# A change to a kernel

A Trainium2 kernel in Tile. Each change is traced through the code before it is run; then its result is given, and at the end why.

## The inputs

From the reference program:

~~~python
D_MODEL = 2048
BATCH = 1
SEQ = 256
DEPTH = 2
DEC_BATCH = 8
DEC_SEQ = 8
PAST_LEN = 2048
PAGE_SIZE = 128
A_HEADS = 8
A_HEAD_DIM = D_MODEL // 16
A_WIDTH = A_HEADS * A_HEAD_DIM
MOBA_BLOCK = 256
MOBA_TOPK = 3
MOBA_Q_CHUNK = 32
REL_BUCKETS = 32
REL_MAX_DIST = 128
B_HEADS = 4
B_HEAD_DIM = D_MODEL // 8
B_WIDTH = B_HEADS * B_HEAD_DIM
MLSTM_CHUNK = 64
C_WIDTH = D_MODEL
CONV_K = 3
N_EVEN = (DEPTH + 1) // 2
N_ODD = DEPTH // 2
EVEN_SPLITS = (A_WIDTH,) * 4 + (B_WIDTH,) * 5 + (B_HEADS, B_HEADS)
EVEN_IN = sum(EVEN_SPLITS)
EVEN_MIX = A_WIDTH + B_WIDTH
ODD_IN = 4 * C_WIDTH
ALPHA = (2.0 * DEPTH) ** 0.25
BETA = (8.0 * DEPTH) ** -0.25
LN_EPS = 1e-5
kernel_name = 'moba_mlstm_shortconv_deepnorm_step'
~~~

The reference program's inputs, by name, type and shape:

~~~text
x_prompt: float32 [1, 256, 2048]
x_sample: float32 [8, 8, 2048]
cache_k: float32 [1, 160, 128, 8, 128]
cache_v: float32 [1, 160, 128, 8, 128]
page_table: int32 [8, 16]
state_C: float32 [1, 8, 4, 256, 256]
state_n: float32 [1, 8, 4, 256]
state_m: float32 [1, 8, 4]
state_conv: float32 [1, 8, 2, 2048]
w_in_even: float32 [1, 2048, 9224]
w_out_even: float32 [1, 2048, 2048]
mlstm_gate_bias: float32 [1, 8]
mlstm_norm_g: float32 [1, 1024]
rel_bias: float32 [8, 32]
w_in_odd: float32 [1, 2048, 8192]
w_out_odd: float32 [1, 2048, 2048]
conv_w: float32 [1, 3, 2048]
ln_g: float32 [2, 2048]
ln_b: float32 [2, 2048]
~~~

## The kernel

This version passes the check below. Parts that the changes do not touch are left out, as marked.

~~~python
import math
from contextlib import ExitStack
import concourse.bass as bass
import concourse.tile as tile
from concourse import mybir
from concourse._compat import with_exitstack
F32 = mybir.dt.float32
F32R = mybir.dt.float32r
I32 = mybir.dt.int32
AF = mybir.ActivationFunctionType
OP = mybir.AluOpType
AX = mybir.AxisListType
PSUM = bass.MemoryType.PSUM
DRAM = bass.MemoryType.DRAM
D = 2048
T = 256
NB = 8
NS = 8
N = T + NB * NS
KT = D // 128
AH = 8
BH = 4
DK = 256
NPG = 16
NPOOL = 160
NEG = -1e30
ALPHA = (2.0 * 2) ** 0.25
EPS = 1e-5
SCALE = 128 ** -0.5
EVEN_TILES = 73
N_TILES = EVEN_TILES + 16 + 64 + 16
C_ID, C_CM, C_SM, C_LT, C_OB, C_END = 0, 128, 256, 320, 384, 392
S_LG, S_LB, S_NG, S_CW, S_GB, S_M0, S_REL, S_HIST, S_END = 0, 32, 64, 72, 120, 122, 130, 138, 394
HOLD = "hold"
OUT_ORDER = [8, 9, 10, 11, 12, 13, 0, 1, 2, 3, 4, 5, 6, 7, 14, 15]
MLSTM_ORDER = ("h0", "h1", "g0", "h2", "g1", "h3", "g2", "g3")
TAIL = 4
SLACK = 0.3
LATE = 4.0
def _rev(ap, first, n):
    return bass.AP(tensor=ap.tensor, offset=ap.offset + first, ap=[list(ap.ap[0]), [-1, n]])
def _free(ap, off, dims):
    return bass.AP(tensor=ap.tensor, offset=ap.offset + off, ap=[list(ap.ap[0])] + [list(d) for d in dims])
class Plan:
    def __init__(self):
        self.pe = self.act = self.dve = self.dma = self.t = 0.0
    def spend(self, engine, cost):
        self.t = max(getattr(self, engine), self.t) + cost
        setattr(self, engine, self.t)
        self.t += 0.1
    def metered(self, engine, fn, fixed, rate):
        def call(out, *a, **k):
            n = max(math.prod(x.shape[1:]) for x in (out,) + a[:1] if hasattr(x, "shape"))
            self.spend(engine, fixed + rate * n)
            return fn(out, *a, **k)
        return call
class Metered:
    def __init__(self, plan, engine, obj, fixed, rate):
        self.__dict__.update(plan=plan, engine=engine, obj=obj, cost=(fixed, rate))
    def __getattr__(self, name):
        return self.plan.metered(self.engine, getattr(self.obj, name), *self.cost)
class Chain:
    def __init__(self, plan):
        self.plan = plan
        self.queue = []
        self.urgent = []
        self.done = set()
        self.names = set()
        self.held = False
        self.t = 0.0
    def add(self, name, gen):
        self.names.add(name)
        self.queue.append((name, gen, self.plan.t))
    def add_urgent(self, name, gen):
        self.urgent.append((name, gen, self.plan.t))
    def step(self, paced=False):
        while self.queue or self.urgent:
            if self.urgent and not self.held:
                self.queue[0:0] = self.urgent
                self.urgent = []
            name, gen, t = self.queue[0]
            t = max(t, self.t)
            if paced and (t > self.plan.pe + SLACK or self.plan.dve > self.plan.pe + LATE):
                return False
            self.plan.t = t
            try:
                self.held = next(gen) is HOLD
                self.t = self.plan.t
                return True
# ... lines 90 to 95 left out
    def until(self, name):
        while name not in self.done:
            assert self.queue or self.urgent, name
            self.step()
    def flush(self):
        while self.step():
            pass
@with_exitstack
def trunk_kernel(ctx, tc, x_in, kc, vc, pages, cst_in, seg_in, hot_in, small_in, c0_in, n0_in, w_in,
# ... lines 105 to 109 left out
    def mm(out, lhsT, rhs, **k):
        plan.spend("pe", math.prod(rhs.shape[1:]) * (4 if rhs.dtype == F32 else 1) / 2400)
        plan.t -= 0.1
        nc.tensor.matmul(out, lhsT=lhsT, rhs=rhs, **k)
    def transpose(out, in_, identity):
        plan.spend("pe", 0.11)
        plan.t -= 0.1
        nc.tensor.transpose(out, in_, identity)
    ctx.enter_context(tc.manual_schedule())
    pc = ctx.enter_context(tc.tile_pool(name="pc", bufs=1))
    px = ctx.enter_context(tc.tile_pool(name="px", bufs=1))
    st = ctx.enter_context(tc.tile_pool(name="st", bufs=1))
    ps = ctx.enter_context(tc.tile_pool(name="ps", bufs=1, space=PSUM))
    dr = ctx.enter_context(tc.tile_pool(name="dr", bufs=1, space=DRAM))
    def bank(tag, bufs, shape=(128, 512)):
        return ps.tile(list(shape), F32, name=tag, tag=tag, bufs=bufs)
# ... lines 126 to 130 left out
    cst = pc.tile([128, C_END], F32, name="cst")
    small = pc.tile([128, S_END], F32, name="small")
    pt = pc.tile([1, NB * NPG], I32, name="pt")
    eps = pc.tile([128, 1], F32, name="eps")
    ones = pc.tile([128, 128], F32, name="ones")
# ... lines 136 to 140 left out
    Xh = px.tile([128, KT, N], F32R, name="Xh")
    Xl = px.tile([128, KT, N], F32R, name="Xl")
    M = px.tile([128, KT, N], F32, name="M")
    def split(h, l, src):
        act(h, src, AF.Copy)
        dve.tensor_tensor(l, src, h.bitcast(F32), op=OP.subtract)
    items = []
    podd = {}
    LIN = "lin"
    class Lin:
        def __init__(self, ct, post, tag=LIN, x=None, n=N):
            self.ct, self.post, self.tag, self.x, self.n, self.ps = ct, post, tag, x or even_x, n, None
    def even_x(kt):
        return Xh[:, kt, :], Xl[:, kt, :]
    class Item:
        def __init__(self, load, pe, post=None, before=None, pre=None):
            self.load, self.pe, self.post = load, pe, post
            self.before, self.pre = before, pre
            self.group = 1
            self.parts = ()
    def lin_load(ct, half):
        def f(raw):
            nc.sync.dma_start(raw, w_in[ct, half])
        return f
    def lin_pe(lt, half):
        def f(hl, between):
            h, l = hl
            if half == 0:
                if f"post{lt.ct - 2}" in C.names:
                    C.until(f"post{lt.ct - 2}")
                lt.ps = lin_bank() if lt.tag == LIN else kv_bank()
            o = lt.ps[:, :lt.n]
            for k in range(8):
                kt = half * 8 + k
                c = slice(k * 128, k * 128 + 128)
                xh, xl = lt.x(kt)
# ... lines 177 to 182 left out
    def lin_items(lt):
        return [Item(lin_load(lt.ct, half), lin_pe(lt, half), (lambda lt=lt: lt.post(lt.ps[:, :lt.n])) if half else None)
                for half in range(2)]
    def group_items(lts, step):
        out = []
        for half in range(2):
            its = [Item(lin_load(lt.ct, half), None, (lambda lt=lt: lt.post(lt.ps[:, :N])) if half else None)
                   for lt in lts]
            def pe(hls, between, half=half):
                if half == 0:
                    for lt in lts:
                        lt.ps = lin_bank() if lt.tag == LIN else kv_bank()
                for k0 in range(0, 8, step):
                    for lt, (h, l) in zip(lts, hls):
                        for k in range(k0, k0 + step):
                            kt = half * 8 + k
                            c = slice(k * 128, k * 128 + 128)
                            o = lt.ps[:, :N]
# ... lines 201 to 203 left out
                            mm(o, lhsT=l[:, c], rhs=xh, start=False, stop=kt == KT - 1)
            its[0].group = len(lts)
            its[0].pe = pe
            out += its
        return out
    A, B, C = Chain(plan), Chain(plan), Chain(plan)
# ... lines 210 to 215 left out
    def x_load(g):
        nc.sync.dma_start(M[:, 4 * g:4 * g + 4, :], x_in[:, 4 * g:4 * g + 4, :])
    pa = tc.tile_pool(name="pa", bufs=1)
    pa_ = pa.__enter__()
    qs = pa_.tile([128, AH, 64], F32, name="qs")
    ks = pa_.tile([128, AH, 2, 64], F32R, name="ks")
    vs = pa_.tile([128, AH * 128], F32R, name="vs")
    qpad = [pa_.tile([128, AH, 128], F32R, name=f"qpad{i}") for i in range(2)]
    dt15 = pa_.tile([128, 136], F32, name="dt15")
    for q in qpad:
        nc.gpsimd.memset(q.bitcast(F32), 0.0)
    p1 = tc.tile_pool(name="p1", bufs=1)
    p1_ = p1.__enter__()
    qT = M[:, 8:16, 0:T]
    kT = p1_.tile([128, AH, N], F32, name="kT")
    vp = p1_.tile([128, 2, AH, 128], F32, name="vp")
    early = pa_.tile([128, 2048 + 128], F32, name="S", tag="S", bufs=2)
# ... lines 233 to 237 left out
    rel = dr.tile([8, 512], F32, name="rel")
    def bias_rows():
        r = b_bank()
        mm(r[:8, :512], lhsT=small[:32, S_REL:S_REL + 8], rhs=hot[:, :512], start=True, stop=True)
        yield HOLD
        row = early[:8, 1024:1536]
        dve.tensor_tensor(row, r[:8, :512], hot[:8, 512:1024], op=OP.add)
        nc.gpsimd.dma_start(rel, row)
        for b2 in range(2):
            nc.gpsimd.dma_start(dt15[64 * b2:64 * b2 + 64],
                                bass.AP(tensor=rel.tensor, offset=rel.offset + 120, ap=[[512, 8], [1, 8], [1, 136]]))
        yield
    B.add("bias", bias_rows())
    def post_q(h):
        def f(p):
            act(qT[:, h, :], p[:, :T], AF.Copy)
            dve.tensor_copy(qs[:, h, :], p[:, T:])
        return f
    k_seen = [0]
    def post_k(h):
        def f(p):
            act(kT[:, h, :], p, AF.Copy)
            act(ks[:, h, 0, :], p[:, T:], AF.Copy)
            dve.tensor_tensor(ks[:, h, 1, :], p[:, T:], ks[:, h, 0, :].bitcast(F32), op=OP.subtract)
            nc.gpsimd.dma_start(k_out[h], kT[:, h, :])
            k_seen[0] += 1
        return f
    def post_v(h):
        def f(p):
            if h >= 2:
                B.until(f"v{h - 2}")
            v = p1_.tile([128, N], F32, name="vstage", tag="vstage", bufs=2)
            act(v, p, AF.Copy)
            nc.gpsimd.dma_start(v_out[h], v)
            B.add(f"v{h}", v_natural(h, v))
        return f
    def v_natural(h, v):
        yield
        t = b_bank()
        transpose(t[:, 0:128], v[:, 0:128], ident)
        transpose(t[:, 128:256], v[:, 128:256], ident)
        transpose(t[:64, 256:384], v[:, 256:320], ident)
        yield HOLD
        c = slice(h * 128, h * 128 + 128)
        act(vp[:, :, h, :], t[:, :256].rearrange("p (j d) -> p j d", j=2), AF.Copy)
        act(vs[:64, c], t[:64, 256:384], AF.Copy)
        yield HOLD
        dve.tensor_tensor(vs[64:128, c], t[:64, 256:384], vs[:64, c].bitcast(F32), op=OP.subtract)
        yield
    def sigmoid(p, out, last=None):
        act(out, p, AF.Abs)
        act(out, out, AF.Exp, scale=-1.0)
        act(out, out, AF.Ln, bias=1.0)
        yield
        dve.scalar_tensor_tensor(out, p, 0.0, out, op0=OP.min, op1=OP.subtract)
        yield
        act(out if last is None else last, out, AF.Exp)
        yield
    def gate_tile():
        return podd["p"].tile([128, N], F32, name="sg", tag="sg", bufs=2) if podd else pa_.tile([128, N], F32, name="sg", tag="sg")
    def post_ga(h):
        def g(p):
            sg = gate_tile()
            yield from sigmoid(p, sg)
            dve.tensor_tensor(M[:, h, :], p, sg, op=OP.mult)
            B.add(f"attn{h}", prompt_head(h))
        return lambda p: C.add(f"post{cga[h]}", g(p))
    def prompt_head(h):
        bt = p1_.tile([128, 256], F32, name="bt", tag="bt", bufs=2)
        nc.gpsimd.dma_start(bt, bass.AP(tensor=rel.tensor, offset=rel.offset + 512 * h, ap=[[1, 128], [1, 256]]))
        s = b_bank()
        mm(s[:, 0:128], lhsT=qT[:, h, 0:128], rhs=kT[:, h, 0:128], start=True, stop=True)
        mm(s[:, 128:384], lhsT=qT[:, h, 128:256], rhs=kT[:, h, 0:256], start=True, stop=True)
        yield HOLD
        S = p1_.tile([128, 384], F32, name="pS", tag="pS")
        st4 = p1_.tile([128, 8], F32, name="st4", tag="st4", bufs=2)
        dve.scalar_tensor_tensor(S[:, 0:128], s[:, 0:128], SCALE, _rev(bt, 127, 128), op0=OP.mult, op1=OP.add)
        dve.scalar_tensor_tensor(S[:, 128:384], s[:, 128:384], SCALE, _rev(bt, 255, 256), op0=OP.mult, op1=OP.add)
        dve.tensor_reduce(st4[:, 0:1], S[:, 0:128], axis=AX.X, op=OP.max, negate=True)
        dve.tensor_reduce(st4[:, 1:2], S[:, 128:384], axis=AX.X, op=OP.max, negate=True)
        yield
        act(S[:, 0:128], S[:, 0:128], AF.Exp, bias=st4[:, 0:1], accum_out=st4[:, 2:3])
        act(S[:, 128:384], S[:, 128:384], AF.Exp, bias=st4[:, 1:2], accum_out=st4[:, 3:4])
        yield
        dve.reciprocal(st4[:, 4:6], st4[:, 2:4])
        dve.tensor_scalar(S[:, 0:128], S[:, 0:128], st4[:, 4:5], None, op0=OP.mult)
        dve.tensor_scalar(S[:, 128:384], S[:, 128:384], st4[:, 5:6], None, op0=OP.mult)
        yield
        t = b_bank()
        for j in range(3):
            transpose(t[:, j * 128:j * 128 + 128], S[:, j * 128:j * 128 + 128], ident)
        yield HOLD
        P = p1_.tile([128, 384], F32, name="pP", tag="pP")
        act(P, t[:, :384], AF.Copy)
        yield
        o = b_bank()
        mm(o[:, 0:256], lhsT=vp[:, 0, h, :], rhs=P[:, 0:256], start=True, stop=False, skip_group_check=True)
        mm(o[:, 128:256], lhsT=vp[:, 1, h, :], rhs=P[:, 256:384], start=False, stop=True, skip_group_check=True)
        yield HOLD
        dve.tensor_tensor(M[:, h, 0:T], o[:, 0:256], M[:, h, 0:T], op=OP.mult)
        yield
    class Pair:
        pass
    pairs = [Pair() for _ in range(NB // 2)]
    def page(b, j):
        return nc.sync.value_load(pt[0:1, b * NPG + j:b * NPG + j + 1], min_val=0, max_val=NPOOL - 1)
    k_page = {}
    def k_load(b, blk, half):
        def f(raw):
            r = raw.rearrange("p (g f) -> p g f", g=2)
            if half == 0:
                k_page[b, blk] = [page(b, 2 * blk + j) for j in range(2)]
            for j, n in enumerate(k_page[b, blk]):
                nc.sync.dma_start(r[:, j, :], kc[bass.ds(n, 1), half].rearrange("o p f -> (o p) f"))
        return f
    def v_load(b, j):
        def f(raw):
            nc.sync.dma_start(raw, vc[bass.ds(page(b, j), 1)].rearrange("o p f -> (o p) f"))
        return f
    def k_start(p):
        pr = pairs[p]
        if p:
            A.until(f"own{p - 1}")
        pr.S = pa_.tile([128, 2048 + 128], F32, name="S", tag="S", bufs=2)
        pr.G = pa_.tile([128, 8], F32, name="G", tag="G", bufs=2)
        dve.memset(pr.S[:, 2048:2112], NEG)
        for b2 in range(2):
            b = 2 * p + b2
            src = qs[:, :, 8 * b:8 * b + 8]
            hi = _free(qpad[b2], 64 * b2, [[136, 8], [1, 8]])
            lo = _free(qpad[b2], 64 * (1 - b2), [[136, 8], [1, 8]])
            act(hi, src, AF.Copy)
            dve.tensor_tensor(lo, src, hi.bitcast(F32), op=OP.subtract)
    def k_own(p):
        pr = pairs[p]
        o = a_bank()
        for b2 in range(2):
            b = 2 * p + b2
            for h in range(AH):
                mm(o[:, 16 * b2:16 * b2 + 16], lhsT=qpad[b2][:, h, :], rhs=ks[:, h, :, 8 * b:8 * b + 8],
                   start=h == 0, stop=h == 7)
        yield HOLD
        t = pa_.tile([128, 32], F32, name="town", tag="town")
        for b2 in range(2):
            b = 2 * p + b2
            hi, lo = slice(64 * b2, 64 * b2 + 64), slice(64 - 64 * b2, 128 - 64 * b2)
            act(t[hi, 0:16], o[lo, 16 * b2:16 * b2 + 16], AF.Copy, scale=SCALE)
        yield HOLD
        for b2 in range(2):
            b = 2 * p + b2
            hi = slice(64 * b2, 64 * b2 + 64)
            c = slice(2048 + 8 * b, 2056 + 8 * b)
            dve.scalar_tensor_tensor(t[hi, 16:32], o[hi, 16 * b2:16 * b2 + 16], SCALE, t[hi, 0:16],
                                     op0=OP.mult, op1=OP.add)
            dve.tensor_tensor(t[hi, 0:8], t[hi, 16:24], t[hi, 24:32], op=OP.add)
            dve.tensor_tensor(pr.S[hi, c], t[hi, 0:8], _rev(dt15[hi], 7, 8), op=OP.add)
        yield
    def k_item(p, b2, blk, half):
        b = 2 * p + b2
        pr = pairs[p]
        def pe(hl, between):
            if half == 0:
                pr.kps[b2, blk] = kv_bank()
            kps = pr.kps[b2, blk]
            for j in range(4):
                h = 4 * half + j
                for n, part in enumerate(hl):
                    v = part.rearrange("p (g h k) -> p g h k", g=2, h=4)[:, :, j, :]
                    mm(kps[:, :256], lhsT=qpad[b2][:, h, :], rhs=v, start=half + j + n == 0,
                       stop=half == 1 and j == 3 and n == 1)
        def post():
            kps = pr.kps[b2, blk]
            hi, lo = slice(64 * b2, 64 * b2 + 64), slice(64 - 64 * b2, 128 - 64 * b2)
            t = pa_.tile([128, 256], F32, name="tk", tag="tk", bufs=2)
            act(t[hi], kps[lo, :256], AF.Copy, scale=SCALE)
            def add():
                dve.scalar_tensor_tensor(
                    pr.S[hi, blk * 256:blk * 256 + 256], kps[hi, :256], SCALE, t[hi],
                    op0=OP.mult, op1=OP.add, accum_out=pr.G[hi, blk:blk + 1])
                if b2 == 1 and blk == 7:
                    start_softmax(p)
            return add
        def pre():
            if (p, b2, blk, half) == (0, 1, 6, 0) or p and (b2, blk, half) == (0, 0, 0):
                assert k_seen[0] == AH
                A.add_urgent(f"own{p}", k_own(p))
        return Item(k_load(b, blk, half), pe, post if half else None, pre=pre)
    def start_softmax(p):
        A.add(f"softmax{p}", softmax(p))
    def softmax(p):
        pr = pairs[p]
        S, G = pr.S, pr.G
        dve.tensor_tensor(S[:, 1920:2048], S[:, 1920:2048], _rev(dt15, 135, 128), op=OP.add)
        w = pa_.tile([128, 64], F32, name="w", tag="w")
        w2 = pa_.tile([128, 64], F32, name="w2", tag="w2")
        r = pa_.tile([128, 64], F32, name="r", tag="r")
        wi = w.rearrange("p (i j) -> p i j", i=8)
        wi2 = w2.rearrange("p (i j) -> p i j", i=8)
        gj = G[:, None, :].to_broadcast([128, 8, 8])
        gi = G[:, :, None].to_broadcast([128, 8, 8])
        dve.tensor_tensor(wi, gj, gi, op=OP.is_gt)
        dve.tensor_tensor(wi2, gj, gi, op=OP.is_equal)
        dve.tensor_tensor(wi2, wi2, ltri, op=OP.mult)
        dve.tensor_tensor(w, w, w2, op=OP.add)
        dve.tensor_reduce(r[:, 0:8], wi, axis=AX.X, op=OP.add)
        dve.tensor_scalar(r[:, 8:16], r[:, 0:8], 2.5, NEG, op0=OP.is_ge, op1=OP.mult)
        yield
        dve.tensor_reduce(r[:, 16:20], S[:, :1024].rearrange("p (n k) -> p n k", n=4), axis=AX.X, op=OP.max)
        yield
        dve.tensor_reduce(r[:, 20:24], S[:, 1024:2048].rearrange("p (n k) -> p n k", n=4), axis=AX.X, op=OP.max)
        dve.tensor_reduce(r[:, 24:25], S[:, 2048:2112], axis=AX.X, op=OP.max)
        dve.tensor_tensor(r[:, 16:24], r[:, 16:24], r[:, 8:16], op=OP.add)
        dve.tensor_reduce(r[:, 25:26], r[:, 16:25], axis=AX.X, op=OP.max, negate=True)
        dve.tensor_scalar(r[:, 32:40], r[:, 8:16], r[:, 25:26], None, op0=OP.add)
        yield
        for n in range(4):
            act(S[:, n * 256:n * 256 + 256], S[:, n * 256:n * 256 + 256], AF.Exp, bias=r[:, 32 + n:33 + n],
                accum_out=r[:, 40 + n:41 + n])
        yield
        for n in range(4, 8):
            act(S[:, n * 256:n * 256 + 256], S[:, n * 256:n * 256 + 256], AF.Exp, bias=r[:, 32 + n:33 + n],
                accum_out=r[:, 40 + n:41 + n])
        act(S[:, 2048:2112], S[:, 2048:2112], AF.Exp, bias=r[:, 25:26], accum_out=r[:, 48:49])
        yield
        dve.tensor_reduce(r[:, 49:50], r[:, 40:49], axis=AX.X, op=OP.add)
        dve.reciprocal(r[:, 50:51], r[:, 49:50])
        dve.tensor_copy(S[:, 2112:2176], S[:, 2048:2112])
        pr.rinv = pa_.tile([128, 2], F32, name="rinv", tag="rinv", bufs=2)
        for b2 in range(2):
            for o in (0, 64):
                dve.tensor_copy(pr.rinv[o:o + 64, b2:b2 + 1], r[64 * b2:64 * b2 + 64, 50:51])
        yield
        for b2 in range(2):
            for g in range(4):
                yield from p_group(p, b2, g)
            t = a_bank()
            c = slice(64 * b2, 64 * b2 + 64)
            transpose(t[:, :64], S[c, 2048:2176], ident[c, c])
            yield HOLD
            PO = pa_.tile([128, 128], F32R, name="PO", tag="PO", bufs=2)
            act(PO[:, 0:64], t[:, :64], AF.Copy)
            yield HOLD
            dve.tensor_tensor(PO[:, 64:128], t[:, :64], PO[:, 0:64].bitcast(F32), op=OP.subtract)
            pr.PT[b2, 4] = PO
            A.done.add(f"pt{p}.{b2}.4")
            yield
    def p_group(p, b2, g):
        pr = pairs[p]
        while 4 * b2 + g >= pr.pv_done + 3:
            yield
        t = a_bank()
        rows = slice(64 * b2, 64 * b2 + 64)
        for j in range(4):
            c = (4 * g + j) * 128
            transpose(t[:, j * 64:j * 64 + 64], pr.S[rows, c:c + 128], ident[rows, rows])
        yield HOLD
        PT = pa_.tile([128, 4, 128], F32R, name="PT", tag="PT", bufs=3)
        tv = t[:, :256].rearrange("p (j c) -> p j c", c=64)
        act(PT[:, :, 0:64], tv, AF.Copy)
        yield HOLD
        dve.tensor_tensor(PT[:, :, 64:128], tv, PT[:, :, 0:64].bitcast(F32), op=OP.subtract)
        pr.PT[b2, g] = PT
        A.done.add(f"pt{p}.{b2}.{g}")
        yield
    def v_item(p, g, b2, j):
        b = 2 * p + b2
        pg = 4 * g + j
        pr = pairs[p]
        def pre():
            if pg == 15 and p + b2 == 0:
                C.until(f"post{cga[-1]}")
                B.until("v7")
            if pg == 0:
                pr.v[b2] = [kv_bank() for _ in range(2)]
            if j == 0:
                A.until(f"pt{p}.{b2}.{g}")
            if pg == 15:
                A.until(f"pt{p}.{b2}.4")
        def pe(hl, between):
            w = pr.PT[b2, g][:, j, :]
            for hf in range(2):
                for n, part in enumerate(hl):
                    mm(pr.v[b2][hf], lhsT=w, rhs=part[:, hf * 512:hf * 512 + 512], start=pg == 0 and n == 0, stop=False)
            if pg == 15:
                for hf in range(2):
                    mm(pr.v[b2][hf], lhsT=pr.PT[b2, 4], rhs=vs[:, hf * 512:hf * 512 + 512], start=False, stop=True)
            if j == 3:
                pr.pv_done += 1
        def post():
            if pg == 15:
                v_evac(p, b2)
        return Item(v_load(b, pg), pe, post, pre=pre)
    def v_evac(p, b2):
        b = 2 * p + b2
        pr = pairs[p]
        if b:
            A.until(f"out{b - 1}")
        O = pa_.tile([128, AH * 128], F32, name="O", tag="O")
        for hf in range(2):
            act(O[:, hf * 512:hf * 512 + 512], pr.v[b2][hf], AF.Identity, scale=pr.rinv[:, b2:b2 + 1])
        A.add_urgent(f"out{b}", v_out_task(b, O))
    def v_out_task(b, O):
        yield
        for hf in range(2):
# ... lines 542 to 546 left out
            u = pa_.tile([128, 4, 8], F32, name="u", tag="u", bufs=2)
# ... lines 548 to 558 left out
    def open_mlstm():
        B.flush()
        p1.__exit__(None, None, None)
        ml.pool = tc.tile_pool(name="p2", bufs=1)
        ml.p = ml.pool.__enter__()
        ml.ST = ml.p.tile([128, 448], F32, name="dt", tag="dt")[:, 0:N]
        ml.seg = ml.p.tile([128, 3, DK], F32, name="hn", tag="hn").rearrange("p j d -> p (j d)")[0:4, 0:2 * N]
        ml.n0 = ml.p.tile([128, BH, 2, NB], F32, name="n0")
# ... lines 567 to 569 left out
        ml.AT = ml.p.tile([128, 3, 12], F32, name="AT")
        ml.dec = ml.p.tile([128, 32], F32, name="dec")
        ml.negM = ml.p.tile([4, N], F32, name="negM")
        ml.wint = ml.p.tile([4, 64], F32, name="wint")
        ml.kw = ml.p.tile([128, 2, DK], F32, name="kw")
        ml.ks = ml.p.tile([128, DK], F32R, name="kws")
        ml.vs = ml.p.tile([128, 2, DK], F32R, name="vms")
        ml.vn = ml.p.tile([128, 3, 258], F32, name="vn")
        ml.qw = ml.p.tile([128, 2, 8, 64], F32, name="qw")
        ml.qn = ml.p.tile([128, 2, 64], F32, name="qn")
        ml.on = ml.p.tile([128, 8], F32R, name="on")
# ... lines 581 to 584 left out
    def post_gate(p):
# ... lines 586 to 604 left out
        dve.tensor_tensor(s8(am, 0), s8(a, 0), m0, op=OP.max)
        dve.tensor_tensor_scan(Mx, ml.seg[:, N:2 * N], am, NEG, op0=OP.add, op1=OP.max)
        dve.tensor_scalar(ml.negM, Mx, -1.0, None, op0=OP.mult)
        yield
# ... lines 609 to 621 left out
        ml.de = P2.tile([4, 16], F32, name="de", tag="de")
# ... lines 623 to 628 left out
    def row(i, n=128):
        return ident[0:4, i:i + 1].to_broadcast([4, n])
# ... lines 631 to 643 left out
    TOK = [(0, 128), (128, 128), (256, 64)]
    def post_qm(hd, kt):
        def f(p):
            if kt == 0:
                if hd >= 1:
                    B.until(f"read{hd - 1}")
                qm[hd] = ml.p.tile([128, 2, N], F32, name="qm", tag="qm")
            act(qm[hd][:, kt, :], p, AF.Copy)
        return f
    def post_km(hd, kt):
        def f(p):
            if kt == 0:
                km[hd] = ml.p.tile([128, 2, N], F32, name="km", tag="km")
            act(km[hd][:, kt, :], p, AF.Copy, scale=1.0 / 16)
            B.add(f"k{hd}.{kt}", k_natural(hd, kt))
        return f
# ... lines 660 to 674 left out
    def post_vm(hd, kt):
        def f(p):
            v = M[:, 8 + 2 * hd + kt, :]
            act(v, p, AF.Copy)
            B.add(f"v{hd}.{kt}", vm_natural(v, kt))
            if kt == 1:
                B.add(f"mlstm{hd}", mlstm_head(hd))
        return f
# ... lines 683 to 697 left out
    def mlstm_head(hd):
        P2, AT, vn, kw, qw = ml.p, ml.AT, ml.vn, ml.kw, ml.qw
        q, k = qm[hd], km[hd]
        def c_load(b):
            c = P2.tile([128, 512], F32, name="cb", tag="cb", bufs=3)
            nc.gpsimd.dma_start(c, c0_in[hd, b])
            return c
# ... lines 705 to 713 left out
        dt = P2.tile([128, 448], F32, name="dt", tag="dt")
# ... lines 715 to 748 left out
        def k_part(b):
            kb = P2.tile([128, DK], F32R, name="kb", tag="kb", bufs=2)
            act(kb, ml.ks.bitcast(F32), AF.Identity, scale=onb[:, b:b + 1])
            return kb
        hn = P2.tile([128, 3, DK], F32, name="hn", tag="hn")
        sm = P2.tile([128, 64], F32, name="sm", tag="sm")
        dve.memset(sm[:, 32:48], 1.0)
        for j, (c, n) in enumerate(TOK):
# ... lines 757 to 763 left out
            else:
# ... lines 765 to 770 left out
                for b in range(NB):
                    for kt in range(2):
                        mm(t[:64, :256], lhsT=qw[:, kt, b, :], rhs=cb[b][:, kt * 256:kt * 256 + 256], start=False,
                           stop=b == 7 and kt == 1, skip_group_check=True)
                    u = b_bank()
                    for kt in range(2):
# ... lines 777 to 787 left out
                    if b + 3 < NB:
                        cb.append(c_load(b + 3))
            yield HOLD
            dve.tensor_scalar(sm[:n, j:j + 1], t[:n, 256:257], -1.0, col(j, 8, n), op0=OP.mult, op1=OP.max)
# ... lines 792 to 821 left out
        cp = P2.tile([128, 2, 258], F32, name="cp", tag="hn")
# ... lines 823 to 831 left out
    def rsqrt_step(y, var, t):
        dve.tensor_tensor(t, y, y, op=OP.mult)
        dve.scalar_tensor_tensor(t, var, EPS, t, op0=OP.add, op1=OP.mult)
        dve.tensor_scalar(t, t, -0.5, 1.5, op0=OP.mult, op1=OP.add)
        dve.tensor_tensor(y, y, t, op=OP.mult)
    def post_om(j, ct):
        def g(p):
            sg = gate_tile()
            if j in written:
                yield from sigmoid(p, sg)
                dve.tensor_tensor(M[:, 8 + j, :], M[:, 8 + j, :], sg, op=OP.mult)
            else:
                B.until(f"v{j // 2}.{j % 2}")
                written.add(j)
                yield from sigmoid(p, sg, M[:, 8 + j, :])
        return lambda p: C.add(f"post{ct}", g(p))
    def post_gm(j, ct):
        def g(p):
            sg = gate_tile()
            yield from sigmoid(p, sg)
            dve.tensor_tensor(sg, p, sg, op=OP.mult)
            dve.tensor_tensor(M[:, 8 + j, :], M[:, 8 + j, :], sg, op=OP.mult)
        return lambda p: C.add(f"post{ct}", g(p))
    class LN:
        pass
    ln = LN()
    def ln_tile(layer, pool, load, residual):
        def shifted(ft):
            x = residual(ft)
            dve.scalar_tensor_tensor(x, x, ALPHA, ln.c, op0=OP.mult, op1=OP.subtract)
        def make(ft):
            def f(p):
                x, r = residual(ft), M[:, ft, :]
                load(ft + 4)
                if ft == 0:
                    ln.s = pool.tile([128, 2, N], F32, name="lns", tag="lns")
                    ln.c = pool.tile([128, N], F32, name="lnc", tag="lnc")
                    dve.scalar_tensor_tensor(r, x, ALPHA, p, op0=OP.mult, op1=OP.add)
                    t = a_bank()
                    mm(t[:, :N], lhsT=ones, rhs=r, start=True, stop=True)
                    act(ln.c, t[:, :N], AF.Copy, scale=float(KT))
                    dve.tensor_tensor(r, r, ln.c, op=OP.subtract)
                    dve.tensor_copy(ln.s[:, 0, :], r)
                    act(ln.s[:, 1, :], r, AF.Square)
                    shifted(1)
                else:
                    dve.tensor_tensor(r, x, p, op=OP.add)
                    ln.q = pool.tile([128, N], F32, name="lnq", tag="lnq", bufs=2)
                    act(ln.q, r, AF.Square)
                    if ft < KT - 1:
                        dve.tensor_tensor(ln.s[:, 0, :], ln.s[:, 0, :], r, op=OP.add)
                        dve.tensor_tensor(ln.s[:, 1, :], ln.s[:, 1, :], ln.q, op=OP.add)
                h, l = X2["h"][:, ft, :N], X2["l"][:, ft, :N]
                if layer == 0:
                    g = small[:, S_LG + ft:S_LG + ft + 1]
                    act(h, r, AF.Identity, scale=g)
                    dve.scalar_tensor_tensor(l, r, g, h.bitcast(F32), op0=OP.mult, op1=OP.subtract)
                elif ft < KT - 1:
                    split(h, l, r)
                if ft < KT - 2:
                    shifted(ft + 2)
            return f
        return make
    def ln_finish(pool):
        ta, tb = a_bank(), b_bank()
        for t, a, b in ((ta, ln.s[:, 0, :], M[:, KT - 1, :]), (tb, ln.s[:, 1, :], ln.q)):
            mm(t[:, :N], lhsT=ones, rhs=a, start=True, stop=False)
            mm(t[:, :N], lhsT=ones, rhs=b, start=False, stop=True)
        yield HOLD
        mean, w, y = ln.c, pool.tile([128, N], F32, name="lnw", tag="lnw"), pool.tile([128, N], F32, name="lny", tag="lny")
        var = pool.tile([128, N], F32, name="lnv", tag="lnv")
        act(w, ta[:, :N], AF.Square)
        dve.tensor_tensor(var, tb[:, :N], w, op=OP.subtract)
        act(y, var, AF.Ln, bias=eps)
        act(y, y, AF.Exp, scale=-0.5)
        act(mean, ta[:, :N], AF.Copy)
        dve.tensor_scalar(var, var, EPS, -0.5, op0=OP.add, op1=OP.mult)
        dve.tensor_tensor(w, y, y, op=OP.mult)
        dve.tensor_tensor(w, w, var, op=OP.mult)
        dve.scalar_tensor_tensor(y, w, 1.5, y, op0=OP.add, op1=OP.mult)
        ln.mean, ln.y = mean, y
    def ln_norm(ft, mean, y):
        r = M[:, ft, :]
        dve.tensor_tensor(r, r, mean, op=OP.subtract)
        dve.tensor_tensor(r, r, y, op=OP.mult)
    def ln_affine(layer, ft, out):
        c = layer * 16 + ft
        act(out, M[:, ft, :], AF.Identity, scale=small[:, S_LG + c:S_LG + c + 1], bias=small[:, S_LB + c:S_LB + c + 1])
    def mark_before(its, fn):
        its[0].before = fn
        return its
    def split_x(first, last):
        for n in range(first, last):
            kt = OUT_ORDER[n]
            split(Xh[:, n, :], Xl[:, n, :], M[:, kt, :])
    ct = 0
    def take(n):
        nonlocal ct
        r = list(range(ct, ct + n))
        ct += n
        return r
    cq, ck, cv, cga = take(8), take(8), take(8), take(8)
    first = [Lin(c, post_q(h), "kv" if h == 2 else LIN) for h, c in enumerate(cq)]
    def with_x(load, before, after):
        def f(raw):
            for g in before:
                x_load(g)
            load(raw)
            for g in after:
                x_load(g)
        return f
    def x_parts(g):
        return lambda: split(Xh[:, 4 * g:4 * g + 4, :], Xl[:, 4 * g:4 * g + 4, :], M[:, 4 * g:4 * g + 4, :])
    items += group_items(first[:3], 4)
    for n, (before, after, parts) in enumerate([((0,), (), (0,)), ((), (), ()), ((), (1,), ()), ((), (2, 3), (1,)), ((), (), (2,)), ((), (), (3,))]):
        items[n].load = with_x(items[n].load, before, after)
        items[n].parts = [x_parts(g) for g in parts]
    for lt in first[3:]:
        items += lin_items(lt)
    lh = []
    for h, c in enumerate(ck):
        lh += lin_items(Lin(c, post_k(h)))
    for h in range(AH):
        lh += lin_items(Lin(cv[h], post_v(h)))
        lh += lin_items(Lin(cga[h], post_ga(h)))
    def first_gate(p):
        open_mlstm()
        C.add(f"post{g_ct}", post_gate(p))
    g_ct = take(1)[0]
    lh += lin_items(Lin(g_ct, first_gate))
    for step in MLSTM_ORDER:
        for n, c in enumerate(take(6 if step[0] == "h" else 4)):
            i = int(step[1])
            if step[0] == "h":
                lh += lin_items(Lin(c, (post_qm, post_km, post_vm)[n // 2](i, n % 2)))
            else:
                lh += lin_items(Lin(c, (post_om, post_gm)[n % 2](2 * i + n // 2, c)))
    assert ct == EVEN_TILES
    for pr in pairs:
        pr.PT, pr.kps, pr.v = {}, {}, {}
        pr.pv_done = 0
    segs = {}
    for p in range(NB // 2):
        segs["K", p] = [k_item(p, b2, blk, half) for b2 in range(2) for blk in range(8) for half in range(2)]
        segs["V", p] = [v_item(p, g, b2, j) for b2 in range(2) for g in range(4) for j in range(4)]
    order = [it for s in ("K0", "K1", "V0", "K2", "V1", "K3", "V2", "V3") for it in segs[s[0], int(s[1])]]
    lh[1].pre = lambda: (posts(), k_start(0))
    items += lh[:2]
    used = 2
    free = len(lh) - TAIL
    head, n_head = 49, 79
    for n, it in enumerate(order):
        if n == 32:
            items += lh[used:used + 4]
            items[-1].pre = lambda: k_start(1)
            used += 4
        if n in (88, 152):
            old = it.pre
            it.pre = lambda old=old, p=n // 64 + 1: (old(), k_start(p))
        items.append(it)
        done = n + 1
        goal = head * done // n_head if done < n_head else head + (free - head) * (done - n_head) // (len(order) - n_head)
        items += lh[used:max(goal, used)]
        used = max(goal, used)
    items += lh[used:]
    def last_half():
        A.until(f"out{NB - 1}")
        B.flush()
        C.flush()
        split_x(0, 8)
    items[-1].pre = last_half
    def to_out_even():
        for n in (8, 10, 12):
            C.step()
            split_x(n, n + 2)
        C.flush()
        split_x(14, 16)
        ml.pool.__exit__(None, None, None)
        pa.__exit__(None, None, None)
        g = tc.tile_pool(name="po", bufs=1)
        podd["g"] = g
        p = podd["p"] = g.__enter__()
        X2["h"] = p.tile([128, KT, N + 2], F32R, name="X2h")
        X2["l"] = p.tile([128, KT, N + 2], F32R, name="X2l")
        X2["U"] = [p.tile([128, 338], F32, name=f"U{i}") for i in range(2)]
        for u in X2["U"]:
            nc.gpsimd.memset(u[:, 0:2], 0.0)
        X2["nc"] = p.tile([128, 16, 18], F32, name="ncv")
        X2["eye"], X2["minus"] = (p.tile([128, 128], F32R, name=n) for n in ("eye", "minus"))
        act(X2["eye"], ident, AF.Copy)
        act(X2["minus"], ones, AF.Copy, scale=-1.0)
        for ft in range(4):
            residual_load(ft)
        for i, o in enumerate((S_LG, S_LB)):
            split(X2["h"][:, :, N + i], X2["l"][:, :, N + i], small[:, o:o + KT])
    X2 = {}
    class Late:
        def tile(self, *a, **k):
            return podd["p"].tile(*a, **k)
    late = Late()
    xr = {}
    def residual_load(ft):
        if ft < KT:
            xr[ft] = late.tile([128, N], F32, name="xr", tag="xr", bufs=5)
            nc.gpsimd.dma_start(xr[ft], x_in[:, ft, :])
    make = ln_tile(0, late, residual_load, lambda ft: xr[ft])
    lts = [Lin(c, make(ft), "kv") for ft, c in enumerate(take(16))]
    its = []
    for lt in lts:
        its += lin_items(lt)
    items += mark_before(its, to_out_even)
    def ln_even():
        yield from ln_finish(late)
        nc.scalar.preload_act_table_set("silu_and_others")
        B.done.add("stats")
    def to_odd():
        B.add("ln", ln_even())
    def odd_x(kt):
        return X2["h"][:, kt, :], X2["l"][:, kt, :]
    def normed(p):
        B.until("stats")
        t = late.tile([128, N], F32, name="z", tag="z", bufs=3)
        e = late.tile([128, 2], F32, name="ze", tag="ze", bufs=3)
        act(e, p[:, N:N + 2], AF.Copy)
        dve.scalar_tensor_tensor(t, ln.mean, e[:, 0:1], p[:, :N], op0=OP.mult, op1=OP.subtract)
        dve.tensor_tensor(t, t, ln.y, op=OP.mult)
        return t, e[:, 1:2]
    odd = {}
    s3 = lambda ap: ap.rearrange("p (b s) -> p b s", b=8)
    sample10 = lambda ap, o: _free(ap, 256 + o, [[10, 8], [1, 8]])
    def post_c(ft):
        def f(p):
            t, a = normed(p)
            dve.tensor_scalar(t, t, a, None, op0=OP.subtract)
            odd["c", ft] = t
        return f
    def post_xin(ft):
        def f(p):
            c = odd.pop(("c", ft))
            U = X2["U"][ft % 2]
            act(_free(U, 258, [[10, 8], [1, 2]]), small[:, S_HIST + 16 * ft:S_HIST + 16 * ft + 16].rearrange("p (b k) -> p b k", b=8),
                AF.Copy)
            t, a = normed(p)
            dve.scalar_tensor_tensor(U[:, 2:258], t[:, :T], a, c[:, :T], op0=OP.subtract, op1=OP.mult)
            dve.scalar_tensor_tensor(_free(U, 260, [[10, 8], [1, 8]]), s3(t[:, T:]), a, s3(c[:, T:]),
                                     op0=OP.subtract, op1=OP.mult)
            w = lambda k: small[:, S_CW + 16 * k + ft:S_CW + 16 * k + ft + 1]
            y = late.tile([128, 336], F32, name="yc", tag="yc", bufs=2)
            act(y, U[:, 0:336], AF.Identity, scale=w(0))
            dve.scalar_tensor_tensor(y, U[:, 1:337], w(1), y, op0=OP.mult, op1=OP.add)
            dve.scalar_tensor_tensor(y, U[:, 2:338], w(2), y, op0=OP.mult, op1=OP.add)
            ncv = X2["nc"]
            act(ncv[:, ft, 0:2], U[:, 256:258], AF.Copy)
            act(ncv[:, ft, 2:18].rearrange("p (b k) -> p b k", b=8), _free(U, 266, [[10, 8], [1, 2]]), AF.Copy)
            odd["y", ft] = y
            if ft == KT - 1:
                nc.gpsimd.dma_start(conv_out, ncv)
        return f
    def post_g(ft):
        def f(p):
            y = odd["y", ft]
            t, a = normed(p)
            sg = gate_tile()
            act(sg, t, AF.Silu, scale=-1.0, bias=a)
            dve.scalar_tensor_tensor(sg[:, :T], sg[:, :T], -1.0, y[:, :T], op0=OP.mult, op1=OP.mult)
            dve.scalar_tensor_tensor(s3(sg[:, T:]), s3(sg[:, T:]), -1.0, _free(y, 258, [[10, 8], [1, 8]]),
                                     op0=OP.mult, op1=OP.mult)
            odd["m", ft] = sg
        return f
    def post_b(ft):
        def f(p):
            sg = odd.pop(("m", ft))
            t, a = normed(p)
            dve.scalar_tensor_tensor(sg, t, a, sg, op0=OP.subtract, op1=OP.mult)
            split(Xh[:, ft, :], Xl[:, ft, :], sg)
            ln_norm(ft, ln.mean, ln.y)
            ln_affine(0, ft, M[:, ft, :])
        return f
    lts = []
    for ft in range(KT):
        for kind in (post_c, post_xin, post_g, post_b):
            lts.append(Lin(take(1)[0], kind(ft), "kv", x=odd_x, n=N + 2))
    its = []
    for lt in lts:
        its += lin_items(lt)
    items += mark_before(its, to_odd)
    make = ln_tile(1, late, lambda ft: None, lambda ft: M[:, ft, :])
    for ft, c in enumerate(take(16)):
        its = lin_items(Lin(c, make(ft), "kv"))
        if ft == 0:
            its[0].before = B.flush
        if ft == KT - 1:
            its[0].before = lambda: nc.scalar.preload_act_table_set("natural_log_exp_and_others")
        items += its
    assert ct == N_TILES
    RAW, HL = 5, 5
# ... lines 1128 to 1132 left out
    def ahead(limit):
        nonlocal n_load, n_split
        while True:
            moved = False
            if n_load < len(items) and n_load < n_split + RAW:
                raws[n_load] = st.tile([128, 1024], F32, name="raw", tag="raw", bufs=RAW)
                items[n_load].load(raws[n_load])
                plan.dma = max(plan.dma, ready.get(n_load - RAW, 0.0) + 2.0) + 1.5
                loaded[n_load] = plan.dma + 0.9
                n_load += 1
                moved = True
            elif n_split < min(len(items), limit) and n_split < pe_done + HL and n_split < n_load:
                for f in items[n_split].parts:
                    f()
                h = st.tile([128, 1024], F32R, name="sh", tag="sh", bufs=HL)
                l = st.tile([128, 1024], F32R, name="sl", tag="sl", bufs=HL)
# ... lines 1149 to 1156 left out
    def stages():
        C.step(True)
        A.step(True)
        B.step(True)
    def posts():
        nonlocal pending
        again = []
        for f, t in pending:
            plan.t = t
            f = f()
            if callable(f):
                again.append((f, plan.t))
        pending = again
    ahead(HL)
    i = 0
    while i < len(items):
        it = items[i]
        g = it.group
        if it.before:
# ... lines 1176 to 1197 left out
        pe_done = i + g
        pending += [(items[i + n].post, end) for n in range(g) if items[i + n].post]
        i += g
    for f, t in pending:
# ... lines 1202 to 1204 left out
    total, sh, sl = (late.tile([128, N], t, name=n, tag=n) for n, t in (("lst", F32), ("lsh", F32R), ("lsl", F32R)))
# ... lines 1206 to 1227 left out
def _bucket(d):
    import numpy as np
    n = np.maximum(d, 0)
    nf = np.maximum(n, 1).astype(np.float32)
    large = 16 + (np.log(nf / np.float32(16)) / np.float32(math.log(128 / 16)) * np.float32(16)).astype(np.int32)
    return np.where(n < 16, n, np.minimum(large, 31))
def _constants():
# ... lines 1235 to 1237 left out
    cst[:, C_ID:C_ID + 128] = np.eye(128)
    cst[:, C_CM:C_CM + 128] = np.where(i[:, None] <= i[None, :], 0.0, NEG)
    j = np.arange(64)
    ok = (j[:, None] // 8 == j[None, :] // 8) & (j[:, None] <= j[None, :])
    cst[:64, C_SM:C_SM + 64] = np.where(ok, 0.0, NEG)
    e = np.arange(8)
    cst[:, C_LT:C_LT + 64] = (e[None, :] < e[:, None]).reshape(1, 64)
# ... lines 1245 to 1248 left out
    hot[31, :512] -= 1.0
    hot[:, 512:] = np.where(d < 0, NEG, 0.0)
    seg = np.zeros((4, 2 * N), np.float32)
    starts = [0] + [T + 8 * b for b in range(NB)]
    seg[:, :N] = 1.0
    seg[:, starts] = 0.0
    seg[:, [N + s for s in starts]] = NEG
    return cst, seg, hot
def _tiles(w, cols, rows=range(KT)):
    import numpy as np
    w = np.concatenate([w[128 * k:128 * k + 128] for k in rows])
    t = np.stack([w[:, c:c + 128] for c in cols])
    n = len(cols)
    return t.reshape(n, 2, 8, 128, 128).transpose(0, 1, 3, 2, 4).reshape(n, 2, 128, 1024)
def kernel(x_prompt, x_sample, cache_k, cache_v, page_table, state_C, state_n, state_m, state_conv,
# ... lines 1264 to 1313 left out
    args = [nc.dram_tensor(n, a.shape, mybir.dt.from_np(a.dtype), kind="ExternalInput").ap() for n, a in arrays.items()]
    args += [nc.dram_tensor(n, s, F32, kind="ExternalOutput").ap() for n, s in outs.items()]
# ... lines 1316 to 1333 left out
~~~

## The check

Each version is built for the chip and then run in the instruction-level simulator with its race detector on. The run must end, and the outputs must be finite and agree with the reference within bounds. A version can fail by a data race, a semaphore race, a deadlock, NaN or inf, wrong values, a read of memory that it has not written, or a refusal by the build. The simulator fills memory that was never written with NaN and refuses most reads of bytes that still belong to an earlier tile. Tile gives a tile its slot at its first write; tiles of one tag take their slots in the order in which the code first writes them, while other ready work may be reordered; a deadlock over slots is found when the kernel is built.

## Change 1, to the kernel above

~~~diff
--- before.py
+++ after.py
@@ -358,9 +358,6 @@
         pr = pairs[p]
         if p:
             A.until(f"own{p - 1}")
-        pr.S = pa_.tile([128, 2048 + 128], F32, name="S", tag="S", bufs=2)
-        pr.G = pa_.tile([128, 8], F32, name="G", tag="G", bufs=2)
-        dve.memset(pr.S[:, 2048:2112], NEG)
         for b2 in range(2):
             b = 2 * p + b2
             src = qs[:, :, 8 * b:8 * b + 8]
@@ -418,6 +415,10 @@
                     start_softmax(p)
             return add
         def pre():
+            if (b2, blk, half) == (0, 0, 0):
+                pr.S = pa_.tile([128, 2048 + 128], F32, name="S", tag="S", bufs=2)
+                pr.G = pa_.tile([128, 8], F32, name="G", tag="G", bufs=2)
+                dve.memset(pr.S[:, 2048:2112], NEG)
             if (p, b2, blk, half) == (0, 1, 6, 0) or p and (b2, blk, half) == (0, 0, 0):
                 assert k_seen[0] == AH
                 A.add_urgent(f"own{p}", k_own(p))
@@ -985,6 +986,9 @@
             items += lh[used:used + 4]
             items[-1].pre = lambda: k_start(1)
             used += 4
+        if n in (80, 144, 208, 224, 240) and items[-1].post is order[n - 1].post and used < len(lh):
+            items.append(lh[used])
+            used += 1
         if n in (88, 152):
             old = it.pre
             it.pre = lambda old=old, p=n // 64 + 1: (old(), k_start(p))
~~~

### Trace

1. The hunks in order.
   - Hunk 1 removes from `k_start(p)` the creation of `pr.S` (tag S, bufs 2), `pr.G` (tag G, bufs 2) and the memset of `pr.S[:, 2048:2112]`.
   - Hunk 2 puts the same three lines in `k_item.pre` under `(b2, blk, half) == (0, 0, 0)`.
   - Hunk 3 may append `lh[used]` before order items 80, 144, 208, 224, 240. It touches lin banks, C/B chain timing and raw/sh/sl order.

2. Order numbering: K0 0-31, K1 32-63, V0 64-95, K2 96-127, V1 128-159, K3 160-191, V2 192-223, V3 224-255. `segs["K", p]` starts at b2=0, blk=0, half=0, so creation falls at n=0, 32, 96, 160. Is that `pre` overwritten anywhere? The n=32 assignment goes to `items[-1]` after four lh items were appended, so to an lh item. The n=88 and 152 wrappers call `old()`, and they sit on V items. All four creations survive.

3. Who uses `pr.S` before that point? `k_own(p)` is added in the same `pre`, below the memset, for p≥1; for p=0 it is added at (0,1,6,0), n=28. Its body runs only when stepped. `post` writes S at half 1 of block 0, a later item. `softmax(p)` starts after blk 7 of b2=1. What remains in `k_start` writes only `qpad`. The memset therefore still precedes own's write of `pr.S[hi, c]`, and the NEG columns are written before softmax reads 2048:2112.

4. Slots of tag S: `early`, S0, S1, S2, S3 alternate over two. S1 replaces `early`; its memset moved from the preceding lh item's `pre` to n=32, so every access to `early` that was traced before is still traced before. S2 replaces S0. Formerly it came at n=88 (V0 index 24, b2=1, g=2), when group 3 could still be untraced. At n=96, item 95 has already run `A.until("pt0.1.3")` (j==0, n=92) and `A.until("pt0.1.4")`, the last transpose of S0. S3 at n=160 stands likewise to S1 after item 159. The DVE memset waits only on work traced earlier, so no slot cycle forms. G0's readers are in the first stages of softmax(0), long past.

5. Which insertions fire? len(lh)=16+32+2+80=130, free=126, and goal=49+77*(done-79)//177 from done=79.
   - n=80: done 79 gives 49 and done 80 gives 49, so `items[-1]` is order[79], whose post closure matches. Fires with `lh[49]`.
   - n=144: 64→27, 65→28, so an lh item was last. Does not fire.
   - n=208: 128→55, 129→56. No.
   - n=224: 144→62, 145→63. No.
   - n=240: 160→69, 161→70. No.
   
   After n=80 used=50, and the old goal reaches 50 only at done=82; `max(goal, used)` keeps each item exactly once. One item moves ahead of order[80] and order[81].

6. `lh[49]` is half 1 of `g_ct`; lh[48], its half 0, went in at done=79, so `lt.ps` exists. Its post is `first_gate`: `open_mlstm` does `B.flush()` and closes p1. Could attn7 reach B after p1 is closed? attn7 is added by `post_ga(7)`, finished when `post31` is done. Order[79] is V0 index 15: p=0, b2=0, g=3, j=3, pg=15. Its `pre` runs `C.until(f"post{cga[-1]}")` and `B.until("v7")`. That item still precedes `lh[49]`, so attn7 is queued and the flush traces it. This placement does not lose this guard.

7. Other p1 users: `post_k` and `post_v` belong to lh 0-45, all earlier. `softmax`, `v_evac` and `gate_tile` use pa_. The p2 tiles then wait for p1 accesses already traced. Lines of `open_mlstm` and `post_gate` are partly left out; the printed part names nothing from order[80] or 81.

8. Banks: the lin bank is held for a shorter span. Order[80].pre takes two kv banks and waits for pt0.1.0; group 4 needs pv_done≥2, and it is 4 by then. v_evac(0,0) gets more room, not less. The gate accumulation stays start to stop in its own bank; interleaved groups are in other tiles, so no other group's start clears its `has_written` bits.

9. The memset is fp32 in SBUF on VectorE, legal as before. No tile shape, tag or bufs changed, so space is unchanged. The moved memset's neighbours on DVE carry no dependency on S.

10. Weighing: the riskiest access is p2 memory opened two items earlier, closed by order[79]'s `C.until` together with `B.flush()`. The S reuse gains margin. Residual risk lies in the left-out scheduling lines. Forecast: a pass.

Verdict before the run: it passes the check (chance of passing: 90 in 100).

### Result

The version passed the check.

## Why change 1 passed

A near version deadlocked:

~~~text
DeadlockException: Deadlock detected!
Tile S_5057 (needed by I-5059, InstMemset from kernel.py::55) is waiting for a slot of tag 'S' (without tag= or offset=, a tile's tag is its name) of pool 'pa' (bufs=2); all of that tag's slots are held by S_2347, S_784.
Tile raw_5072 (needed by I-5082, InstDMACopy from kernel.py::355) is waiting for a slot of tag 'raw' (without tag= or offset=, a tile's tag is its name) of pool 'st' (bufs=5); all of that tag's slots are held by raw_4944, raw_4966, raw_5005, raw_5034, raw_5046.
If the tiles on a line above must be live at the same time, raise bufs= for their tag or give some of them another tag.
  line 1319, in kernel: with tile.TileContext(nc) as tc:
~~~

From that version to this one:

~~~diff
--- before.py
+++ after.py
@@ -359,7 +359,4 @@
         if p:
             A.until(f"own{p - 1}")
-        pr.S = pa_.tile([128, 2048 + 128], F32, name="S", tag="S", bufs=2)
-        pr.G = pa_.tile([128, 8], F32, name="G", tag="G", bufs=2)
-        dve.memset(pr.S[:, 2048:2112], NEG)
         for b2 in range(2):
             b = 2 * p + b2
@@ -419,4 +416,8 @@
             return add
         def pre():
+            if (b2, blk, half) == (0, 0, 0):
+                pr.S = pa_.tile([128, 2048 + 128], F32, name="S", tag="S", bufs=2)
+                pr.G = pa_.tile([128, 8], F32, name="G", tag="G", bufs=2)
+                dve.memset(pr.S[:, 2048:2112], NEG)
             if (p, b2, blk, half) == (0, 1, 6, 0) or p and (b2, blk, half) == (0, 0, 0):
                 assert k_seen[0] == AH
~~~

The easiest place to break was the reuse of tag `S` in pool `pa`. Two slots serve `early` and the four pair tiles, so pair 2's `S` needs pair 0's slot.

In the near version, `k_start(2)` made that tile and issued `dve.memset(pr.S[:, 2048:2112], NEG)` at n=88. The wrapper's `old()` had waited only for `pt0.1.2`. The transposes of group 3 and of `S[c, 2048:2176]` could still be untraced. The last of these transposes writes an `a_bank()` tile (one slot), which group 3's tile frees only after the later `dve.tensor_tensor` for the low half of `PT`, which would then queue behind the memset. The message fits such a cycle: InstMemset waits for `S_5057` while `S_2347` and `S_784` hold both slots. These are likely pairs 2, 1 and 0; the message names neither pairs nor the unfinished reader. The waiting `raw` load is likely a consequence.

Here `if (b2, blk, half) == (0, 0, 0):` makes the tile at n=96. By then item 95 has run `A.until(f"pt{p}.{b2}.4")`, which follows pair 0's last read of `S`. Pair 3 at n=160 stands likewise to pair 1.

The rule is from the task's slot statement and the message: a first write waits for a free slot, so the old tile's last reader must not queue behind it. The kernel before the change also had the n=88 creation. There, likely, only the `Plan` pacing had stepped chain A far enough; the item inserted at n=80 shifted it.

On a chip. No chip run of this version is shown, and a pass in the simulator leaves that open.

The trace in hindsight. Step 4 decided it: it found that at n=88 "group 3 could still be untraced" and that n=96 lies after `pt0.1.4`. Recounting gives 130 lh items, one insertion at n=80, and `lh[49]` moving ahead of order[80] and order[81].

Step 10 calls p2 memory the riskiest access, yet the near run shows that the `S` slot was the tight one. Step 4 did not say that the insertion alone would deadlock with the old placement. Step 9's remark about the memset's DVE neighbours was not shown. Step 7 rested partly on left-out lines of `open_mlstm` and `post_gate`; the pass settles that doubt for the simulator only.

To carry over. When a change shifts the item order of a paced schedule, check for each reused slot that an explicit wait, here `A.until(f"pt{p}.{b2}.4")`, puts the old tile's last reader ahead of the new tile's first write in code order, and does not leave that to the pacing.
